# A change to a kernel

A Trainium2 kernel in raw Bass. Each change is traced through the code before it is run; then its result is given, and at the end why.

## The inputs

From the reference program:

~~~python
D_MODEL = 1024
BATCH = 1
SEQ = 256
DEPTH = 2
N_MIXERS = 2
N_HEADS = 4
QK_DIM = D_MODEL // (2 * N_HEADS)
V_DIM = D_MODEL // N_HEADS
CHUNK = 128
GATE_CAP = 15.0
CONV_WIDTH = 3
D_FF = 4 * D_MODEL
EPS = 1e-6
N_MLSTM_LAYERS = (DEPTH + 1) // 2
N_CONV_LAYERS = DEPTH // 2
QK_COLS = N_HEADS * QK_DIM
MLSTM_IN = 2 * QK_COLS + 2 * D_MODEL + 2 * N_HEADS
CONV_IN = 3 * D_MODEL
DEPTH_2 = 1
N_MEM = 256
D_MIX = D_MODEL
RET_WIDTH = D_MIX // 2
RET_HEADS = 4
RET_HEAD_DIM = RET_WIDTH // RET_HEADS
POOL_WIDTH = D_MIX - RET_WIDTH
POOL_WINDOWS = (2, 4, 8, 16)
POOL_GROUP = POOL_WIDTH // len(POOL_WINDOWS)
IN_COLS = 4 * RET_WIDTH + POOL_WIDTH
ROPE_BASE = 10000.0
XA_HEADS = 4
XA_HEAD_DIM = D_MODEL // XA_HEADS
D_FF_2 = ((8 * D_MODEL // 3 + 255) // 256) * 256
_drawn_inputs = setup_inputs
def setup_inputs(seed=0):
    out = dict(first_inputs(seed))
    for name, value in second_inputs(seed + 1).items():
        if name != "x":
            out[name + "_2"] = value
    return out
def setup_inputs(seed=0):
    import zlib
    import numpy as np
    out = dict(_drawn_inputs(seed))
    spreads = {}
    factors = {'mix_norm_g_2': 8.0,
     'ret_gn_g_2': 8.0,
     'pool_scale_2': 3.168,
     'xa_norm_g_2': 8.0,
     'mem_norm_g_2': 8.0,
     'ffn_norm_g_2': 8.0,
     'ffn_conv_b_2': 39.329}
    for name, (base, spread) in spreads.items():
        noise = np.random.default_rng([zlib.crc32(name.encode()), seed]).standard_normal(out[name].shape)
        drawn = base * np.exp(spread * noise) if base else spread * noise
        out[name] = __import__('jax').numpy.asarray(drawn.astype(out[name].dtype))
    for name, factor in factors.items():
        out[name] = (out[name] * factor).astype(out[name].dtype)
    return out
~~~

## The kernel

This version passes the check below. Parts that the changes do not touch are left out, as marked.

~~~python
import math
from contextlib import ExitStack
import numpy as np
import concourse.bass as bass
from concourse import mybir
P = 128
T = 256
TT = T // P
D = 1024
C = D // P
F1 = 4 * D
F2 = ((8 * D // 3 + 255) // 256) * 256
NH = 4
# ... lines 14 to 17 left out
XH = D // NH
# ... lines 19 to 23 left out
SLAB = 16 * P
HALF = SLAB // 2
RAW = 4
HL = 2
# ... lines 28 to 53 left out
NPAR = _c
FT = 2 * F2 // P
FC = F2 // P
NORMS = ["pre", "pre", "post", "pre", "post", "pre", "post", "pre", "post", "pre", "pre", "pre", "last"]
def build(nc, xT, memT, pos, weights, wgate, params, poolw, tri, mask, select, decay, freq, recount, out):
    f32, f32r, i32 = mybir.dt.float32, mybir.dt.float32r, mybir.dt.int32
    ALU, ACT, AX = mybir.AluOpType, mybir.ActivationFunctionType, mybir.AxisListType
    ctx = ExitStack()
    with ctx:
        place = [nc.sbuf_base + (-nc.sbuf_base) % 64]
        def sb(name, shape, dt, at=None):
            size = int(np.prod(shape[1:])) * 4
            if at is None:
                off = place[0]
                place[0] += (size + 31) // 32 * 32
            else:
                off = at[0]
                at[0] += (size + 31) // 32 * 32
            return nc.alloc_sbuf_tensor_at(name, list(shape), dt, offset=off)
# ... lines 73 to 79 stand in the diff
        memL = sb("memL", [P, C, T], f32r)
        memk = sb("memk", [P, C, T], f32)
# ... lines 82 to 98 stand in the diff
        squares = sb("squares", [P, 4, 2, T], f32, at)
        sq = [squares[:, i, :, :] for i in range(4)]
        end = at[0]
        at = [scratch]
        hrelu = [sb(f"hrelu{i}", [P, 2, T], f32, at) for i in range(2)]
        hsq = [sb(f"hsq{i}", [P, 2, T], f32, at) for i in range(2)]
        at = [scratch + C * T * 4]
        ang = sb("ang", [P, T], f32, at)
        turn = sb("turn", [P, T], f32, at)
        part = sb("part", [P, T], f32, at)
        at = [scratch]
        mem = sb("mem", [P, C, T], f32, at)
        at = [scratch]
# ... lines 112 to 117 left out
        at = [region]
# ... lines 119 to 126 left out
        at = [region]
# ... lines 128 to 166 left out
        at = [mixer]
# ... lines 168 to 174 left out
        at = [mixer]
# ... lines 176 to 183 left out
        ro = sb("ro", [P, NH, T], f32, at)
        rosq = sb("rosq", [P, NH, T], f32, at)
        at2 = [at[0]]
        rms8 = sb("rms8", [P, NH, TT], f32, at2)
        rr8 = sb("rr8", [P, NH, TT], f32, at2)
        poolwt = sb("poolwt", [P, NH, P], f32, at2)
        recountt = sb("recountt", [P, NH, 16], f32, at2)
        PADW = 16
        upl = [sb(f"upl{i}", [P, 2, PADW + T], f32, at2) for i in range(2)]
        sl = [sb(f"sl{i}", [P, PADW + T], f32, at2) for i in range(2)]
        assert at2[0] <= hidden_end, at2
        pooled, yret = ropc, rops
# ... lines 196 to 202 stand in the diff
        xp = [sb(f"xp{i}", [P, TT, T], f32, at) for i in range(2)]
        xpn = [sb(f"xpn{i}", [P, TT, T], f32, at) for i in range(2)]
        xpT = [sb(f"xpT{i}", [P, TT, T], f32, at) for i in range(2)]
        xmax = sb("xmax", [P, NH, TT], f32, at)
        xneg = sb("xneg", [P, NH, TT], f32, at)
        xsum = sb("xsum", [P, NH, TT], f32, at)
        xrec = sb("xrec", [P, NH, TT], f32, at)
        assert place[0] <= nc.sbuf_usable_end, (place, nc.sbuf_usable_end)
        po = [ctx.enter_context(nc.psum_tensor(f"po{i}", [P, 2, 512], f32)) for i in range(2)]
        pn = ctx.enter_context(nc.psum_tensor("pn", [P, 512], f32))
        pa = ctx.enter_context(nc.psum_tensor("pa", [P, 512], f32))
        pb = ctx.enter_context(nc.psum_tensor("pb", [P, 512], f32))
        pc = ctx.enter_context(nc.psum_tensor("pc", [P, 512], f32))
        bank_of = (pb, pc, pn, pa)
        s_raw = [sem(f"raw_loaded{i}") for i in range(RAW)]
        s_hi, s_lo = sem("weights_hi"), sem("weights_lo")
        s_slab = sem("slab_done")
        s_half = sem("first_half_done")
        s_first = sem("first_half_loaded")
        s_group = sem("glu_group_done")
        s_drain = {"A": sem("drained_act"), "V": sem("drained_dve")}
        s_par, s_cst, s_mem = sem("params_loaded"), sem("ident_and_wgates_loaded"), sem("memory_loaded")
        s_x = [sem(f"x_loaded{i}") for i in range(4)]
        s_set, s_causal = sem("constants_set"), sem("masks_loaded")
# ... lines 227 to 233 stand in the diff
        s_mixH, s_mix = sem("mix_hi"), sem("mix_ready")
        s_hs, s_hidH, s_hid = sem("hidden_squared"), sem("hidden_hi"), sem("hidden_ready")
        s_wgs, s_gates, s_gz, s_gt, s_gcap, s_sp = [sem("gates_" + n) for n in (
            "weights_gained", "multiplied", "biased", "tanh", "capped", "softplus")]
        s_cum, s_av, s_avT, s_mrow, s_mT, s_md, s_em = [sem("m_" + n) for n in (
            "log_sums", "a", "a_turned", "row_maxima", "maxima_turned", "minus_m", "exp_minus_m")]
        s_osig = sem("output_gate_sigmoid")
        s_S, s_darg, s_dexp, s_P, s_num, s_numk = [sem("head_" + n) for n in (
            "scores", "exponents", "decays", "probabilities", "numerator", "numerator_kept")]
        s_hms, s_hr, s_hn, s_hT, s_mixf = [sem("head_" + n) for n in ("mean_sq", "r", "normed", "turned", "gated")]
        s_u, s_cv, s_cf = [sem("conv_" + n) for n in ("input", "last_tap", "output")]
        s_pos, s_rc = sem("positions_loaded"), sem("retention_consts_loaded")
# ... lines 246 to 253 stand in the diff
        s_fc, s_fcd, s_fs, s_fh, s_fH, s_f = [sem("glu_" + n) for n in (
            "last_tap", "other_taps", "silu", "product", "hi", "ready")]
        s_gained = sem("output_gained")
        s_outv, s_outp, s_out = sem("output_ready_dve"), sem("output_ready_pool"), sem("output_stored")
        def col(name, i=0, n=1):
            return par[:, PCOL[name] + i:PCOL[name] + i + n]
        def over_pair(ap):
            return ap.rearrange("p (a t) -> p a t", a=1).to_broadcast([P, 2, T])
        def slot(g):
            return po[g % 2]
        def kept_before(norm):
            pre = sum(k == "pre" for k in NORMS[:norm])
# ... lines 266 to 279 left out
        def _(sp):
            sp.dma_start(x[:, 0:2, :], xT[:, 0:2, :]).then_inc(s_x[0], 16)
            sp.dma_start(par[:, :], params).then_inc(s_par, 16)
# ... lines 283 to 288 left out
            for dst, src in [(ident[:, :], tri[1, :, :]), (wg[:, :, :], wgate)]:
                sp.dma_start(dst, src).then_inc(s_cst, 16)
# ... lines 291 to 320 left out
        def _(pe):
# ... lines 322 to 327 left out
            def products(psum, n, w, k, aH, aL, ac, start, stop):
                wc = slice(k * 256 + n * P, k * 256 + (n + 1) * P)
                pe.matmul(psum[:, n, 0:T], wH[w][:, wc], aH[:, ac, :], start=start, stop=False)
                pe.matmul(psum[:, n, 0:T], wH[w][:, wc], aL[:, ac, :], start=False, stop=False)
                return pe.matmul(psum[:, n, 0:T], wL[w][:, wc], aH[:, ac, :], start=False, stop=stop)
            def slab(s, w, psum, aH, aL, c0=0, first=True, last=True, ready=None, between={}):
                for k in range(8):
# ... lines 335 to 338 left out
                    for n in range(2):
                        mm = products(psum, n, w, k, aH, aL, c0 + k, first and k == 0, last and k == 7)
                    if k == 3:
                        mm.then_inc(s_half, 1)
                    if k in between:
                        between[k]()
                mm.then_inc(s_slab, 1)
            def slab_by_token(s, w, psum, aH, aL, between={}):
                for k in range(8):
# ... lines 348 to 350 left out
                    for t in range(TT):
                        tc = slice(t * P, t * P + P)
                        pe.matmul(psum[:, t, 0:256], aH[:, k, tc], wH[w][:, wc], start=k == 0, stop=False)
                        pe.matmul(psum[:, t, 0:256], aL[:, k, tc], wH[w][:, wc], start=False, stop=False)
                        mm = pe.matmul(psum[:, t, 0:256], aH[:, k, tc], wL[w][:, wc], start=False, stop=k == 7)
                    if k == 3:
                        mm.then_inc(s_half, 1)
                    if k in between:
                        between[k]()
                mm.then_inc(s_slab, 1)
            def phase_slab(name, i, aH, aL, by_token=False, ready=None, between={}):
                s, g = SLAB0[name] + i, GROUP0[name] + i
                slot_free(g)
                if by_token:
                    slab_by_token(s, s % HL, slot(g), aH, aL, between)
                else:
                    slab(s, s % HL, slot(g), aH, aL, ready=ready, between=between)
            def fill(n, between={}):
                if n == 4:
                    pe.wait_ge(s_mm, 4)
                phase_slab(f"f{n}", 0, memH, memL, by_token=n >= 4, between=between)
            def norm_sums(n):
                if n:
                    pre, other = kept_before(n)
                    if NORMS[n - 1] == "pre":
                        pe.wait_ge(s_Rs, pre)
                    else:
                        pe.wait_ge(s_t, 4 * other)
                if n == 1:
                    pe.wait_ge(s_darg, NH)
                pe.wait_ge(s_sqa, squares_added(n + 1))
                pe.wait_ge(s_sq, 4 * n + 4)
                for t in range(TT):
                    tc = slice(t * P, t * P + P)
                    squared = [sq[0][:, 0, tc]]
                    if NORMS[n] != "pre":
                        squared += [sq[3][:, 0, tc], sq[3][:, 1, tc]]
                    for k, chunk in enumerate(squared):
# ... lines 389 to 397 stand in the diff
            def scores(h):
                bank, row = (pc, pn) if h % 2 else (pa, pb)
                if h == 1:
                    pe.wait_ge(s_md, 1)
                if h >= 2:
                    pe.wait_ge(s_P, h - 1)
                    pe.wait_ge(s_darg, h - 1)
                pe.matmul(bank[:, 0:T], kT[:, h, 0:P], qT[:, h, :], start=True, stop=True)
                pe.matmul(bank[:, T:T + P], kT[:, h, P:T], qT[:, h, P:T], start=True, stop=True)
                pe.matmul(row[:, 0:T], selt[:, h, :], mrow[0][:, P:P + T], start=True, stop=True).then_inc(s_S, 1)
            def numerator(h):
# ... lines 409 to 418 left out
            def turn_head(h):
# ... lines 420 to 424 left out
                for e in range(2):
                    for t in range(TT):
                        mm = pe.transpose(pn[:, e * T + t * P:e * T + t * P + P],
                                          hn[h % 2][:, t, e * P:(e + 1) * P], ident[:, :])
                mm.then_inc(s_hT, 1)
            def gates(t, chunks):
                pe.wait_ge(s_wgs, 1)
                for k in chunks:
                    mm = pe.matmul(pa[:, t * 8:t * 8 + 8], x[:, k, t * P:(t + 1) * P], wgs[:, k, :], start=k == 0, stop=k == C - 1)
                if t == TT - 1 and k == C - 1:
                    mm.then_inc(s_gates, 1)
            def log_sums():
# ... lines 437 to 441 left out
                pe.matmul(pa[:, NH:2 * NH], ones[:, :], softp[:, 0, :], start=False, stop=True).then_inc(s_cum, 1)
            def turn_a():
                pe.wait_ge(s_av, 1)
                for t in range(TT):
                    mm = pe.transpose(pb[0:NH, t * P:(t + 1) * P], av[:, t, :], ident[:, :])
                mm.then_inc(s_avT, 1)
            def turn_maxima():
                pe.wait_ge(s_mrow, 1)
                pe.wait_ge(s_Rs, 1)
                for t in range(TT):
                    mm = pe.transpose(pn[:, t * NH:(t + 1) * NH], mrow[0][:, P + t * P:P + (t + 1) * P], ident[0:NH, 0:NH])
                mm.then_inc(s_mT, 1)
# ... lines 454 to 458 left out
            for _ in range(14):
                pe.matmul(pn[:, 0:P], ones[:, :], ones[:, :], start=True, stop=True)
            phase_slab("qk", 0, xnH, xnL, ready=(s_xn, 0))
            phase_slab("qk", 1, xnH, xnL, between=norm(0) | {6: lambda: gates(0, range(4)), 7: lambda: gates(0, range(4, 8))})
            phase_slab("qk", 2, xnH, xnL, between={0: lambda: gates(1, range(4)), 1: lambda: gates(1, range(4, 8))})
            phase_slab("qk", 3, xnH, xnL, between={6: log_sums})
            phase_slab("v", 0, xnH, xnL, by_token=True, between={1: turn_a})
            phase_slab("v", 1, xnH, xnL, by_token=True, between={2: first_scores, 3: turn_maxima, 7: lambda: scores(1)})
            phase_slab("v", 2, xnH, xnL, by_token=True, between={4: lambda: scores(2)})
            phase_slab("v", 3, xnH, xnL, by_token=True, between={1: lambda: scores(3)})
            phase_slab("o", 0, xnH, xnL, between={0: lambda: numerator(0), 1: lambda: norm_sums(1), 5: lambda: norm_spread(1),
                                                  6: lambda: numerator(1)})
            phase_slab("o", 1, xnH, xnL, between={1: lambda: turn_head(0), 2: lambda: numerator(2), 6: lambda: turn_head(1),
                                                  7: lambda: numerator(3)})
            phase_slab("o", 2, xnH, xnL, between={5: lambda: turn_head(2)})
            phase_slab("o", 3, xnH, xnL, between={7: lambda: turn_head(3)})
            def fillers(names, n_norm):
                fill(names[0], {1: lambda: norm_sums(n_norm), 4: lambda: norm_spread(n_norm)})
                for n in names[1:]:
                    fill(n)
            def out_phase(name, mix0, names, n_norm, between={}):
                for i in range(4):
                    phase_slab(name, i, mixH, mixL, ready=(s_mix, mix0) if i == 0 else None, between=between if i == 0 else {})
                fillers(names, n_norm)
            def mlp(layer, feed, n_norm, names):
                up, down = f"up{layer}", f"down{layer}"
                s0, g0 = SLAB0[up], GROUP0[up]
                d0 = DRAIN[g0][1]
                for j in range(4):
                    phase_slab(up, j, xnH, xnL, ready=(s_xn, 4 * feed) if j == 0 else None,
                               between=norm(n_norm) if j == 1 else {})
                with pe.Fori(0, 3) as i:
                    for j in range(4):
                        pe.wait_ge(s_drain["V"], i * 4 + (d0 + 4 + j - 2))
                        slab(i * 4 + (s0 + 4 + j), (s0 + j) % HL, slot(g0 + j), xnH, xnL)
                s0, g0 = SLAB0[down], GROUP0[down]
                d0 = DRAIN[g0][1]
                with pe.Fori(0, 2) as i:
                    for j in range(2):
                        slot_free(g0 + j)
                        pe.wait_ge(s_drain["A"], i * 2 + (d0 + j - 2))
                        for kk in range(4):
                            b = s0 + 4 * j + kk
                            slab(i * 8 + b, b % HL, slot(g0 + j), hH, hL, c0=8 * kk, first=kk == 0, last=kk == 3,
                                 ready=(s_hid, 16 * layer + 4 * kk) if j == 0 else None)
                fillers(names, n_norm + 1)
# ... lines 505 to 510 left out
            def ret_scores(h):
# ... lines 512 to 514 left out
                bank = pc if h % 2 else pa
                pe.matmul(bank[:, 0:T], rk[:, h, 0:P], rq[:, h, :], start=True, stop=True)
                pe.matmul(bank[:, T:T + P], rk[:, h, P:T], rq[:, h, P:T], start=True, stop=True).then_inc(s_rS, 1)
            def ret_values(h):
# ... lines 519 to 526 left out
                bank = bank_of[h]
                pe.matmul(bank[:, 0:T], rv[:, 0, h * RH:(h + 1) * RH], rs[h][:, 0:T], start=True, stop=False)
                pe.matmul(bank[:, P:T], rv[:, 1, h * RH:(h + 1) * RH], rs[h][:, T:T + P], start=False, stop=True)\
                    .then_inc(s_rO, 1)
            def pool_product(j):
                pe.wait_ge(s_pool, j + 1)
                pe.wait_ge(s_rc, 48)
                if j:
                    pe.wait_ge(s_ro, 1)
                else:
                    pe.wait_ge(s_rs, 3)
                for e in range(2):
                    mm = pe.matmul((pb if j else pa)[:, e * T:(e + 1) * T], poolwt[:, 2 * j + e, :], pooled[:, e, :], start=True, stop=True)
                mm.then_inc(s_pw, 1)
            def head_squares():
                pe.wait_ge(s_ro, NH)
                for h in range(NH):
                    for t in range(TT):
                        mm = pe.matmul(pn[:, h * TT + t:h * TT + t + 1], rosq[:, h, t * P:(t + 1) * P], ones[:, 0:1],
# ... lines 546 to 555 stand in the diff
            phase_slab("ru", 0, xnH, xnL)
            phase_slab("ru", 1, xnH, xnL, between={4: lambda: ret_scores(0), 6: lambda: ret_scores(1)})
            phase_slab("rv", 0, xnH, xnL, by_token=True, between={1: lambda: ret_scores(2), 4: lambda: ret_scores(3)})
            phase_slab("rv", 1, xnH, xnL, by_token=True, between={5: lambda: pool_product(0)})
            phase_slab("rg", 0, xnH, xnL, between={2: lambda: ret_values(0), 3: lambda: ret_values(1), 4: lambda: ret_values(2),
                                                   5: lambda: ret_values(3)})
            phase_slab("rg", 1, xnH, xnL, between={0: lambda: pool_product(1), 1: head_squares, 5: lambda: head_spread(0),
                                                   6: lambda: (head_spread(1), head_spread(2)), 7: lambda: head_spread(3)})
            for i in range(4):
                phase_slab("out2", i, mixH, mixL, ready=(s_mix, 8) if i == 0 else None)
            def xa_scores(h):
                pe.wait_ge(s_drain["V"], DRAIN[GROUP0["wq"] + h][1])
                bank = pn if h % 2 else pa
# ... lines 569 to 574 left out
                for t in range(TT):
                    for c in range(2):
                        mm = pe.matmul(bank[:, t * T:(t + 1) * T], xq[h % 2][:, c, t * P:(t + 1) * P], memk[:, 2 * h + c, :],
                                       start=c == 0, stop=c == 1)
                mm.then_inc(s_xs, 1)
            def xa_turn(h):
# ... lines 581 to 583 left out
                for m in range(TT):
                    for t in range(TT):
                        mm = pe.transpose(pb[:, m * T + t * P:m * T + (t + 1) * P], xpn[h % 2][:, t, m * P:(m + 1) * P],
                                          ident[:, :])
                mm.then_inc(s_xT, 1)
            def xa_values(h):
# ... lines 590 to 593 left out
                for c in range(2):
                    for m in range(TT):
                        mm = pe.matmul(pc[:, c * T:(c + 1) * T], memv[:, m, h * XH + c * P:h * XH + (c + 1) * P],
                                       xpT[h % 2][:, m, :], start=m == 0, stop=m == 1)
                mm.then_inc(s_xo, 1)
# ... lines 599 to 603 left out
            fill(7, {1: lambda: xa_scores(3), 2: lambda: xa_values(1), 4: lambda: xa_turn(2), 6: lambda: xa_values(2)})
# ... lines 605 to 611 left out
            with pe.Fori(0, (FT // 2 - 2) // 4) as i:
                for j in range(4):
                    pe.wait_ge(s_drain["V"], i * 4 + (d0 + j))
                    slab(i * 4 + (s0 + 2 + j), (s0 + j) % HL, slot(g0 + j), xnH, xnL)
            s0, g0 = SLAB0["fdown"], GROUP0["fdown"]
            for g in range(4):
                slot_free(g0 + g)
                for k in range(FC):
                    for n in range(2):
# ... lines 621 to 626 left out
                        mm = products(slot(g0 + g), n, s % HL, at_ // 2, hH, hL, k, k == 0, k == FC - 1)
                        if at_ == 7:
                            mm.then_inc(s_half, 1)
                        elif at_ == 15:
                            mm.then_inc(s_slab, 1)
                        elif k == FC - 1 and n == 1:
                            mm.then_inc(s_group, 1)
            norm_sums(12)
            norm_spread(12)
        @block.scalar
        def _(act):
            def split(b, i=None, turns=0, halves=(0, 1)):
                if i is None and b >= SLABS:
                    return
                loaded = 16 * (b // RAW + 1)
                for half in halves:
                    if b == 0 and half == 0:
                        act.wait_ge(s_first, 16)
                    else:
                        act.wait_ge(s_raw[b % RAW], loaded if i is None else i * (16 * turns // RAW) + loaded)
                    if b >= HL:
                        act.wait_ge((s_half, s_slab)[half], b - 1 if i is None else i * turns + (b - 1))
                    hs = slice(half * HALF, (half + 1) * HALF)
                    act.activation(wH[b % HL][:, hs], raw[b % RAW][:, hs], ACT.Copy).then_inc(s_hi, 1)
# ... lines 651 to 664 left out
            def mem_pair(p):
                act.wait_ge(s_mem, 16)
                act.wait_ge(s_sum, 1)
# ... lines 668 to 670 left out
            def keep_R(n, dst):
                act.wait_ge(s_R, n + 1)
                act.activation(dst, pn[:, 128:128 + T], ACT.Copy).then_inc(s_Rs, 1)
# ... lines 674 to 676 left out
            def keep_values(name, i, dst, r, norm_done):
                psum = group(name, i)
                act.wait_ge(s_r, norm_done)
# ... lines 680 to 682 left out
            def keep_y(psum, g, gain):
                act.activation(squares[:, g, :, :], psum[:, :, 0:T], ACT.Square).then_inc(s_sq, 1)
                for e in range(2):
                    if isinstance(g, int):
                        dst, by = y[:, 2 * g + e, :], col(gain, 2 * g + e)
                    else:
                        dst, by = y[:, bass.ts(g * 2 + e, 1), :], par[:, bass.ts(g * 2 + (PCOL[gain] + e), 1)]
# ... lines 690 to 695 left out
            act.activation(warm[:, :], ones[:, 0:1], ACT.Square)
# ... lines 697 to 717 left out
            def keep_vx(h):
                keep_values("v", h, lambda t: vx[:, t, h, 0:VD], rtok, 1)
# ... lines 720 to 726 left out
            def keep_numerator(h):
# ... lines 728 to 732 left out
                for t, bank in enumerate((pc, pb)):
                    act.activation(num[h % 2][:, t, :], bank[:, 0:VD + 1], ACT.Copy)
                    k = act.activation(junk[:, :], bank[:, 0:VD], ACT.Square, accum_out=ssq[:, h, t:t + 1])
# ... lines 736 to 780 left out
            def boundary(filler, post, gain, value=None):
                nxt = SLAB0[filler] + 2
                if value is not None:
                    split(nxt)
                    fill_values(value)
                    nxt += 1
# ... lines 787 to 790 left out
                split(nxt, halves=(0,))
                feed_squares(2)
                feed_squares(3)
                split(nxt, halves=(1,))
            def fill_values(h):
                keep_values(f"f{4 + h}", 0, lambda t: memv[:, t, h * XH:(h + 1) * XH], rmem, 2)
            def mlp(layer, gain, n_norm):
# ... lines 798 to 808 left out
                for n in range(4):
                    split(s0 + n + 2)
                    if n == 0:
                        keep_R(n_norm, Rs[:, :])
# ... lines 813 to 873 left out
            def silu_g(i):
                act.wait_ge(s_drain["V"], DRAIN[GROUP0["rg"] + i][1])
                act.activation(rsg[:, 2 * i:2 * i + 2, :], rsg[:, 2 * i:2 * i + 2, :], ACT.Silu).then_inc(s_rsg, 1)
# ... lines 877 to 887 left out
            for i in range(2):
                split(u0 + i + 4)
                keep_values("rv", i, lambda t: rv[:, t, i * 256:(i + 1) * 256], rtok, 10)
# ... lines 891 to 897 left out
            mix_hi(ret_y[0][:, :, :], 2, (s_ry, 1))
            silu_g(1)
            mix_hi(ret_y[1][:, :, :], 3, (s_ry, 2))
# ... lines 901 to 905 left out
            def softmax(h):
# ... lines 907 to 909 left out
                bank = pn if h % 2 else pa
                for t in range(TT):
                    k = act.activation(xp[h % 2][:, t, :], bank[:, t * T:(t + 1) * T], ACT.Exp, scale=XH ** -0.5,
# ... lines 913 to 948 left out
            def taps(n, i=None):
# ... lines 950 to 957 left out
                for e in range(2):
                    t = 2 * n + e
                    if i is None:
                        w, b = par[:, wcol + t:wcol + t + 1], par[:, bcol + t:bcol + t + 1]
                    else:
                        w, b = par[:, bass.ts(i * 8 + (wcol + t), 1)], par[:, bass.ts(i * 8 + (bcol + t), 1)]
# ... lines 964 to 1004 left out
        def _(dve):
# ... lines 1006 to 1010 left out
            def split(b, i=None, turns=0, halves=(0, 1)):
                if i is None and b >= SLABS:
                    return
                for half in halves:
                    hs = slice(half * HALF, (half + 1) * HALF)
                    dve.wait_ge(s_hi, 2 * b + half + 1 if i is None else i * (2 * turns) + (2 * b + half + 1))
                    dve.tensor_tensor(wL[b % HL][:, hs], raw[b % RAW][:, hs], wH[b % HL][:, hs].bitcast(f32), ALU.subtract)\
                        .then_inc(s_lo, 1)
            def feed_pair(n, p, gain):
                for c in (2 * p, 2 * p + 1):
                    dve.wait_ge(s_xnH, C * n + c + 1)
                    k = dve.scalar_tensor_tensor(xnL[:, c, :], x[:, c, :], col(gain, c), xnH[:, c, :].bitcast(f32),
                                                 ALU.mult, ALU.subtract)
                k.then_inc(s_xn, 1)
            def mem_pair(p):
                for c in (2 * p, 2 * p + 1):
                    dve.wait_ge(s_mmH, c + 1)
                    k = dve.scalar_tensor_tensor(memL[:, c, :], mem[:, c, :], col("gmem", c), memH[:, c, :].bitcast(f32),
                                                 ALU.mult, ALU.subtract)
                k.then_inc(s_mm, 1)
# ... lines 1031 to 1042 stand in the diff
            def keep(name, i, dst, R=None):
                psum = group(name, i)
                dve.tensor_tensor(dst, psum[:, :, 0:T], over_pair(Rs[:, :] if R is None else R), ALU.mult)\
                    .then_inc(s_drain["V"], 1)
            def mix_lo(src, pair, n):
                dve.wait_ge(s_mixH, n + 1)
                dve.tensor_tensor(mixL[:, 2 * pair:2 * pair + 2, :], src, mixH[:, 2 * pair:2 * pair + 2, :].bitcast(f32),
                                  ALU.subtract).then_inc(s_mix, 1)
            dve.memset(ones[:, :], 1.0)
            dve.memset(minus_half[:, :], -0.5)
            dve.memset(mrow[0][:, 0:P], 0.0)
            dve.memset(mrow[1][:, 0:P], 0.0)
            dve.memset(vx[:, :, :, VD:VD + 1], 1.0).then_inc(s_set, 1)
            dve.wait_ge(s_par, 16)
            feed_pair(0, 0, "g00")
            split(0, halves=(0,))
            feed_pair(0, 1, "g00")
            split(0, halves=(1,))
            feed_pair(0, 2, "g00")
            feed_pair(0, 3, "g00")
            split(1)
# ... lines 1064 to 1070 stand in the diff
            split(2, halves=(1,))
            dve.wait_ge(s_Rs, 1)
            keep("qk", 0, qT[:, 0:2, :])
            split(3)
            dve.wait_ge(s_gates, 1)
            for t in range(TT):
                k = dve.scalar_tensor_tensor(gz[:, t, :], pa[:, t * 8:t * 8 + 8], rtok[:, t:t + 1], col("bgates", 0, 2 * NH),
                                             ALU.mult, ALU.add)
            k.then_inc(s_gz, 1)
            keep("qk", 1, qT[:, 2:4, :])
            dve.wait_ge(s_gt, 1)
            dve.tensor_scalar(gcap[:, :, :], gt[:, :, :], CAP, None, ALU.mult).then_inc(s_gcap, 1)
# ... lines 1083 to 1104 left out
            def exponents(h):
# ... lines 1106 to 1108 left out
                row = pn if h % 2 else pb
# ... lines 1110 to 1132 left out
            def gated(h):
# ... lines 1134 to 1137 left out
                for e in range(2):
                    k = dve.scalar_tensor_tensor(mixf[:, e, :], pn[:, e * T:(e + 1) * T], col("ghn", 2 * h + e),
# ... lines 1140 to 1150 left out
            dve.tensor_tensor(mdiff[:, :, :], nb[:, :, :], pn[:, 0:TT * NH].rearrange("p (t h) -> p t h", t=TT), ALU.subtract)\
                .then_inc(s_md, 1)
            probabilities(0)
            mem_pair(2)
            exponents(1)
            split(7)
            probabilities(1)
            mem_pair(3)
            exponents(2)
            split(8, halves=(0,))
            probabilities(2)
            split(8, halves=(1,))
            exponents(3)
# ... lines 1164 to 1170 stand in the diff
            normalise(1)
            gated(0)
            split(10, halves=(1,))
            mix_lo(mixf[:, :, :], 0, 0)
            normalise(2)
            keep_o(1)
            split(11, halves=(0,))
            gated(1)
            normalise(3)
            mix_lo(mixf[:, :, :], 1, 1)
            split(11, halves=(1,))
            keep_o(2)
            split(12, halves=(0,))
            gated(2)
            split(12, halves=(1,))
            mix_lo(mixf[:, :, :], 2, 2)
            keep_o(3)
            split(13, halves=(0,))
            gated(3)
            mix_lo(mixf[:, :, :], 3, 3)
            split(13, halves=(1,))
            def boundary(n, post, filler, feeds, gain, key):
                nxt = SLAB0[filler] + 1
# ... lines 1194 to 1206 stand in the diff
                    dve.tensor_tensor(ys, ys, over_pair(pn[:, 128:128 + T]), ALU.mult).then_inc(s_t, 1)
                def add(p):
                    dve.wait_ge(s_t, 4 * post + p + 1)
                    xs, ys = x[:, 2 * p:2 * p + 2, :], y[:, 2 * p:2 * p + 2, :]
                    dve.tensor_tensor(xs, xs, ys, ALU.add).then_inc(s_xaddV, 1)
                scale(0)
                add(0)
                scale(1)
                scale(2)
                feed_pair(feeds, 0, gain)
                scale(3)
                add(2)
                if two:
                    split(nxt + 1, halves=(1,))
                for p in (1, 2, 3):
                    feed_pair(feeds, p, gain)
                fill_keys(key)
                split(nxt + 2 if two else nxt + 1)
            def out_phase(name):
                for i in range(3):
                    split(SLAB0[name] + i + 2)
# ... lines 1228 to 1234 stand in the diff
                up, down = f"up{layer}", f"down{layer}"
                s0 = SLAB0[up]
                def hidden(n, i=None):
                    dve.wait_ge(s_hidH, 16 * layer + n + 1 if i is None else i * 4 + (16 * layer + n + 1))
                    hs = slice(2 * n, 2 * n + 2) if i is None else bass.ts(i * 4 + n, 2)
                    dve.tensor_tensor(hL[:, hs, :], hsq[n % 2][:, :, :], hH[:, hs, :].bitcast(f32), ALU.subtract)\
                        .then_inc(s_hid, 1)
                def relu(n, i=None):
                    dve.wait_ge(s_slab, s0 + n + 1 if i is None else i * 4 + (s0 + n + 1))
                    dve.scalar_tensor_tensor(hrelu[n % 2][:, :, :], slot(GROUP0[up] + n)[:, :, 0:T], 0.0, over_pair(Rs[:, :]),
                                             ALU.max, ALU.mult).then_inc(s_drain["V"], 1)
                norm_and_split(n_norm, s0 + 2)
# ... lines 1247 to 1313 left out
                dst = (rq if i < 2 else rk)[:, 2 * (i % 2):2 * (i % 2) + 2, :]
                keep("rq", i, dst)
                dve.wait_ge(s_drain["V"], DRAIN[GROUP0["rq"] + i][1])
                if i == 0:
                    dve.wait_ge(s_trigd, 2)
                else:
                    dve.wait_ge(s_rqk, i)
                dve.tensor_tensor(ropc[:, :, :], dst, over_pair(cost[:, :]), ALU.mult).then_inc(s_ropc, 1)
            def decayed(h):
                dve.wait_ge(s_rS, h + 1)
                dve.wait_ge(s_rc, 48)
# ... lines 1325 to 1336 stand in the diff
                for e in range(2):
                    k = dve.scalar_tensor_tensor(ro[:, 2 * hp + e, :], ro[:, 2 * hp + e, :], col("gret", 2 * hp + e),
                                                 bank[:, e * T:(e + 1) * T], ALU.mult, ALU.mult)
                k.then_inc(s_rscaled, 1)
            def ret_out(hp):
                dve.wait_ge(s_rscaled, hp + 1)
                dve.wait_ge(s_rsg, hp + 1)
                if hp == 0:
                    dve.wait_ge(s_mix, 10)
                dve.tensor_tensor(ret_y[hp][:, :, :], ro[:, 2 * hp:2 * hp + 2, :], rsg[:, 2 * hp:2 * hp + 2, :], ALU.mult)\
                    .then_inc(s_ry, 1)
# ... lines 1348 to 1354 left out
            keep("ru", 1, upl[1][:, :, PADW:])
            split(u0 + 4, halves=(0,))
            decayed(2)
            decayed(3)
            split(u0 + 4, halves=(1,))
            split(u0 + 5)
            split(u0 + 6, halves=(0,))
            mix_lo(yret[:, :, :], 0, 8)
            keep("rg", 0, rsg[:, 0:2, :])
            split(u0 + 6, halves=(1,))
            dve.wait_ge(s_rsum, 1)
# ... lines 1366 to 1374 stand in the diff
            keep("rg", 1, rsg[:, 2:4, :])
            mix_lo(ret_y[0][:, :, :], 2, 10)
            ret_out(1)
            mix_lo(ret_y[1][:, :, :], 3, 11)
            split(u0 + 7, halves=(0,))
            split(u0 + 7, halves=(1,))
            def residual(name, i):
                psum = group(name, i)
                dve.tensor_tensor(x[:, 2 * i:2 * i + 2, :], x[:, 2 * i:2 * i + 2, :], psum[:, :, 0:T], ALU.add)\
                    .then_inc(s_drain["V"], 1)
            for i in range(4):
# ... lines 1386 to 1388 left out
            def row_max(h):
                dve.wait_ge(s_xs, h + 1)
                bank = pn if h % 2 else pa
                for t in range(TT):
                    k = dve.reduce_max(xmax[:, h, t:t + 1], bank[:, t * T:(t + 1) * T], AX.X)
# ... lines 1394 to 1440 left out
            def scaled(n, i=None):
# ... lines 1442 to 1446 left out
            def convolve(n, i=None):
# ... lines 1448 to 1450 left out
                for tap in (1, 0):
                    for e in range(2):
                        t = PCOL["fw"] + tap * FT + 2 * n + e
                        w = par[:, t:t + 1] if i is None else par[:, bass.ts(i * 8 + t, 1)]
# ... lines 1455 to 1463 left out
            scaled(0)
            convolve(0)
            scaled(1)
            split(s0 + 3)
            convolve(1)
            with dve.Fori(0, (FT // 2 - 2) // 4) as i:
                for j in range(4):
                    scaled(2 + j, i)
                    split(s0 + 4 + j, i, 4)
                    convolve(2 + j, i)
            s0 = SLAB0["fdown"]
            for s in range(s0 + 2, SLABS + 2):
                split(s)
                for p in range(4):
                    if (44 * (p + 1) - 1) // 16 == s - 2 - s0:
                        dve.wait_ge(*group_done(p))
# ... lines 1480 to 1486 stand in the diff
                ys = y[:, 2 * p:2 * p + 2, :]
                dve.tensor_tensor(ys, ys, over_pair(Rs[:, :]), ALU.mult).then_inc(s_outv, 1)
        @block.gpsimd
        def _(pool):
            chain = [0]
            def link(instruction):
                chain[0] += 1
                instruction.then_inc(s_pch, 1)
                pool.wait_ge(s_pch, chain[0])
            def add_squares(n):
                for p in (1, 2):
# ... lines 1498 to 1508 left out
            def factor(n):
                r = rmem if n == 1 else rtok
                pool.wait_ge(s_ms, n + 1)
                pool.tensor_tensor(r[:, :], ms[:, :], minus_half[:, 0:TT], ALU.pow).then_inc(s_r, 1)
# ... lines 1513 to 1520 left out
            def angles():
# ... lines 1522 to 1526 left out
                pool.wait_ge(s_sum, 8)
# ... lines 1528 to 1546 left out
            for h in range(NH):
                pool.wait_ge(s_hms, h + 1)
                pool.tensor_tensor(hr[:, h, :], hms[:, h, :], minus_half[:, 0:TT], ALU.pow).then_inc(s_hr, 1)
# ... lines 1550 to 1580 left out
            pool.wait_ge(s_rms, 1)
            pool.tensor_tensor(rr8[:, :, :].rearrange("p h t -> p (h t)"), rms8[:, :, :].rearrange("p h t -> p (h t)"),
                               minus_half[:, :], ALU.pow).then_inc(s_rr, 1)
# ... lines 1584 to 1602 left out
def _slabs(w, by=8):
    k, n = w.shape
    a = w.reshape(k // (by * P), by, P, n // 256, 256).transpose(3, 0, 2, 1, 4)
    return a.reshape(-1, P, SLAB)
def _stream(w):
    k, n = w.shape
    a = w.reshape(k // P, P, n // 256, 2, P).transpose(2, 0, 3, 1, 4).reshape(-1, 16, P, P)
    return a.transpose(0, 2, 1, 3).reshape(-1, P, SLAB)
def _lay_out(v):
# ... lines 1612 to 1617 left out
    cin = np.stack([c, xh, b], axis=1).reshape(-1, P, SLAB)
# ... lines 1619 to 1622 left out
    weights = cat([
# ... lines 1624 to 1629 left out
        np.stack([gate, val], axis=1).reshape(-1, P, SLAB), _stream(f["ffn_w_down_2"][0])])
# ... lines 1631 to 1673 left out
~~~

## The check

Each version is built for the chip and then run in the instruction-level simulator with its race detector on. The run must end, and the outputs must be finite and agree with the reference within bounds. A version can fail by a data race, a semaphore race, a deadlock, NaN or inf, wrong values, a read of memory that it has not written, or a refusal by the build. The simulator fills memory that was never written with NaN and refuses most reads of bytes that still belong to an earlier tile.

## Change 1, to the kernel above

~~~diff
--- before.py
+++ after.py
@@ -73,7 +73,15 @@
         def sem(name):
             return ctx.enter_context(nc.semaphore(name))
         raw = [sb(f"raw{i}", [P, SLAB], f32) for i in range(RAW)]
+        wH = [sb(f"wH{i}", [P, SLAB], f32r) for i in range(HL)]
+        wL = [sb(f"wL{i}", [P, SLAB], f32r) for i in range(HL)]
         x = sb("x", [P, C, T], f32)
+        par = sb("par", [P, NPAR], f32)
+        warm = sb("warm", [P, 1], f32)
+        ms = sb("ms", [P, TT], f32)
+        minus_half = sb("minus_half", [P, 2 * NH], f32)
+        rtok = sb("rtok", [P, TT], f32)
+        rmem = sb("rmem", [P, TT], f32)
         xnH = sb("xnH", [P, C, T], f32r)
         xnL = sb("xnL", [P, C, T], f32r)
         memH = sb("memH", [P, C, T], f32r)
@@ -82,17 +90,9 @@
         memv = sb("memv", [P, TT, D], f32)
         ident = sb("ident", [P, P], f32)
         ones = sb("ones", [P, P], f32)
-        par = sb("par", [P, NPAR], f32)
-        warm = sb("warm", [P, 1], f32)
-        ms = sb("ms", [P, TT], f32)
-        minus_half = sb("minus_half", [P, 2 * NH], f32)
-        rtok = sb("rtok", [P, TT], f32)
-        rmem = sb("rmem", [P, TT], f32)
-        wH = [sb(f"wH{i}", [P, SLAB], f32r) for i in range(HL)]
-        wL = [sb(f"wL{i}", [P, SLAB], f32r) for i in range(HL)]
         Rs = sb("Rs", [P, T], f32)
         Rm = sb("Rm", [P, T], f32)
-        diag = sb("diag", [P, TT, P], f32)
+        spare = sb("spare", [P, TT, P], f32)
         scratch = place[0]
         at = [scratch]
         y = sb("y", [P, C, T], f32, at)
@@ -196,7 +196,6 @@
         ret_y = (yret, pooled)
         at = [scratch]
         rs = [sb(f"rs{i}", [P, T + P], f32, at) for i in range(NH)]
-        rdiag = [sb(f"rdiag{i}", [P, TT, P], f32, at) for i in range(2)]
         assert at[0] <= scratch + C * T * 4
         at = [mixer]
         xq = [sb(f"xq{i}", [P, 2, T], f32, at) for i in range(2)]
@@ -227,7 +226,7 @@
         s_xnH, s_xn = sem("xn_hi"), sem("xn_ready")
         s_mmH, s_mm = sem("memory_hi"), sem("memory_ready")
         s_sq, s_sqa = sem("squares"), sem("squares_added")
-        s_sum, s_ms, s_r, s_diag, s_R = sem("sumsq"), sem("mean_sq"), sem("r_ready"), sem("diag_ready"), sem("R_done")
+        s_sum, s_ms, s_r, s_R = sem("sumsq"), sem("mean_sq"), sem("r_ready"), sem("R_done")
         s_Rs = sem("R_kept")
         s_t, s_xadd, s_xaddV = sem("y_scaled"), sem("x_added_pool"), sem("x_added_dve")
         s_dch, s_ach, s_pch = sem("dve_chain"), sem("act_chain"), sem("pool_chain")
@@ -246,8 +245,8 @@
         s_trig, s_trigd = sem("angles_ready"), sem("sine_cosine")
         s_rot, s_ropc, s_rops, s_rqk = [sem("rotary_" + n) for n in ("halves_swapped", "cosine_part", "sine_part", "done")]
         s_rS, s_rs, s_rO, s_ro = [sem("ret_" + n) for n in ("scores", "decayed", "output", "output_kept")]
-        s_rsum, s_rms, s_rr, s_rdiag, s_rR, s_rscaled, s_rsg, s_ry = [sem("ret_" + n) for n in (
-            "sumsq", "mean_sq", "r", "diag", "R", "scaled", "gate_silu", "gated")]
+        s_rsum, s_rms, s_rr, s_rR, s_rscaled, s_rsg, s_ry = [sem("ret_" + n) for n in (
+            "sumsq", "mean_sq", "r", "R", "scaled", "gate_silu", "gated")]
         s_pool, s_pw, s_pf = [sem("pool_" + n) for n in ("means", "multiplied", "scaled")]
         s_xs, s_xneg, s_xe, s_xpn, s_xT, s_xpT, s_xo = [sem("xa_" + n) for n in (
             "scores", "minus_max", "exp", "normed", "turned", "turned_kept", "output")]
@@ -389,9 +388,11 @@
                         mm = pe.matmul(pn[:, t:t + 1], chunk, ones[:, 0:1], start=k == 0, stop=k == len(squared) - 1)
                 mm.then_inc(s_sum, 1)
             def norm_spread(n):
-                pe.wait_ge(s_diag, n + 1)
+                pe.wait_ge(s_r, n + 1)
+                r = rmem if n == 1 else rtok
                 for t in range(TT):
-                    mm = pe.matmul(pn[:, 128 + t * P:128 + (t + 1) * P], ones[:, :], diag[:, t, :], start=True, stop=True)
+                    mm = pe.matmul(pn[:, 128 + t * P:128 + (t + 1) * P], r[:, t:t + 1].to_broadcast([P, P]), ident[:, :],
+                                   start=True, stop=True)
                 mm.then_inc(s_R, 1)
             def norm(n):
                 return {2: lambda: norm_sums(n), 5: lambda: norm_spread(n)}
@@ -546,10 +547,11 @@
                                        start=True, stop=True)
                 mm.then_inc(s_rsum, 1)
             def head_spread(h):
-                pe.wait_ge(s_rdiag, h + 1)
+                pe.wait_ge(s_rr, 1)
                 bank, c = pc if h >= 2 else pa, h % 2 * T
                 for t in range(TT):
-                    mm = pe.matmul(bank[:, c + t * P:c + (t + 1) * P], ones[:, :], rdiag[h % 2][:, t, :], start=True, stop=True)
+                    mm = pe.matmul(bank[:, c + t * P:c + (t + 1) * P], rr8[:, h, t:t + 1].to_broadcast([P, P]), ident[:, :],
+                                   start=True, stop=True)
                 mm.then_inc(s_rR, 1)
             for i in range(4):
                 phase_slab("rq", i, xnH, xnL, ready=(s_xn, 16) if i == 0 else None, between=norm(9) if i == 1 else {})
@@ -1031,12 +1033,6 @@
             def mean_square(n):
                 dve.wait_ge(s_sum, n + 1)
                 dve.tensor_scalar(ms[:, :], pn[:, 0:TT], 1.0 / D, EPS, ALU.mult, ALU.add).then_inc(s_ms, 1)
-            def diagonal(n):
-                r = rmem if n == 1 else rtok
-                dve.wait_ge(s_r, n + 1)
-                for t in range(TT):
-                    k = dve.tensor_scalar(diag[:, t, :], ident[:, :], r[:, t:t + 1], None, ALU.mult)
-                k.then_inc(s_diag, 1)
             def group(name, i):
                 dve.wait_ge(s_slab, SLAB0[name] + i + 1)
                 return slot(GROUP0[name] + i)
@@ -1064,7 +1060,6 @@
             mean_square(0)
             split(2, halves=(0,))
             dve.wait_ge(s_cst, 32)
-            diagonal(0)
             dve.tensor_tensor(wgs[:, :, :], wg[:, :, :],
                               col("g00", 0, C).rearrange("p (c o) -> p c o", o=1).to_broadcast([P, C, 2 * NH]), ALU.mult)\
                 .then_inc(s_wgs, 1)
@@ -1164,7 +1159,6 @@
             probabilities(3)
             mean_square(1)
             split(9)
-            diagonal(1)
             normalise(0)
             keep_o(0)
             split(10, halves=(0,))
@@ -1194,13 +1188,9 @@
                 two = nxt == SLAB0[f"f{key}"]
                 split(nxt, halves=(0,))
                 mean_square(n)
+                split(nxt, halves=(1,))
                 if two:
-                    split(nxt, halves=(1,))
-                    diagonal(n)
                     split(nxt + 1, halves=(0,))
-                else:
-                    diagonal(n)
-                    split(nxt, halves=(1,))
                 dve.wait_ge(s_R, n + 1)
                 def scale(p):
                     ys = y[:, 2 * p:2 * p + 2, :]
@@ -1228,7 +1218,6 @@
             def norm_and_split(n, s):
                 mean_square(n)
                 split(s, halves=(0,))
-                diagonal(n)
                 split(s, halves=(1,))
                 dve.wait_ge(s_Rs, kept_before(n)[0] + 1)
             def mlp(layer, n_norm):
@@ -1325,12 +1314,6 @@
                 bank = pc if h % 2 else pa
                 dve.tensor_tensor(rs[h][:, 0:T], bank[:, 0:T], decayt[:, h, :], ALU.mult)
                 dve.tensor_tensor(rs[h][:, T:T + P], bank[:, T:T + P], decayt[:, h, 0:P], ALU.mult).then_inc(s_rs, 1)
-            def ret_diagonal(h):
-                if h >= 2:
-                    dve.wait_ge(s_rR, h - 1)
-                for t in range(TT):
-                    k = dve.tensor_scalar(rdiag[h % 2][:, t, :], ident[:, :], rr8[:, h, t:t + 1], None, ALU.mult)
-                k.then_inc(s_rdiag, 1)
             def ret_scaled(hp):
                 bank = pc if hp else pa
                 dve.wait_ge(s_rR, 2 * hp + 2)
@@ -1366,9 +1349,6 @@
             dve.tensor_scalar(rms8[:, :, :], pn[:, 0:NH * TT].rearrange("p (h t) -> p h t", h=NH), 1.0 / RH, EPS, ALU.mult,
                               ALU.add).then_inc(s_rms, 1)
             mix_lo(yret[:, :, :], 1, 9)
-            dve.wait_ge(s_rr, 1)
-            for h in range(NH):
-                ret_diagonal(h)
             ret_scaled(0)
             ret_out(0)
             ret_scaled(1)
@@ -1480,7 +1460,6 @@
                         xs = x[:, 2 * p:2 * p + 2, :]
                         dve.tensor_tensor(xs, xs, slot(GROUP0["fdown"] + p)[:, :, 0:T], ALU.add).then_inc(s_drain["V"], 1)
             mean_square(12)
-            diagonal(12)
             dve.wait_ge(s_Rs, kept_before(13)[0] + 1)
             for p in range(3):
                 dve.wait_ge(s_gained, p + 1)
~~~

### Trace

1. The hunks in order:
- Allocation: `wH`, `wL`, `par`, `warm`, `ms`, `minus_half`, `rtok`, `rmem` move up in SBUF, and `diag` becomes `spare`, same shape.
- `rdiag` is dropped from the scratch overlay behind `rs`.
- Semaphores `s_diag` and `s_rdiag` go.
- `norm_spread(n)`: waits `s_r >= n+1`. Its stationary operand is `r[:, t:t+1]` broadcast to [128,128], its moving operand `ident`, and its output `pn[:, 128:384]`.
- `head_spread(h)`: waits `s_rr >= 1`. Stationary `rr8[:, h, t:t+1]` broadcast, moving `ident`, output in `pa` or `pc`.
- DVE: `diagonal` and its calls for 0, 1, the boundaries, `norm_and_split` and 12 go.
- DVE: the boundary's splits are rewritten without the `else` branch, in the same order. `ret_diagonal` and `dve.wait_ge(s_rr, 1)` go.

2. Arithmetic. Before, out[m,n] = sum over k of 1 * ident[k,n]*r[k] = r[n]. Now it is sum over k of r[k]*ident[k,n] = r[n]. For t=1 the columns are 256:384, as before. The same holds for `rr8` with c = 0 or 256. The values agree.

3. Operand rules. Both operands are f32 in SBUF, dim 0 steps one partition, and the free step is 0 with count 128. The Trainium skill's SBUF page takes partitions from dim 0 and treats later dims as element steps, so a zero step encodes. The output is 128 fp32 columns in one bank. Fast weight load is off for fp32, so its column-step constraint does not enter. Nothing in the printed lines makes this a build refusal.

4. Layout. The same sizes are summed in another order, each rounded to 32 bytes, so `scratch` stays at the same offset: `spare` keeps the 1024 bytes of `diag`. The names at `scratch` are unchanged, and dropping `rdiag` only shortens an overlay. Space closes.

5. Does `norm_spread` still start after `mean_square` has read `pn[:, 0:2]`? The chain is `mean_square` -> `s_ms` n+1, then pool `factor`: `pool.wait_ge(s_ms, n + 1)` -> `s_r` n+1, then PE `pe.wait_ge(s_r, n + 1)`. PE cannot write bank `pn` while DVE reads it there. Ordered.

6. The removed `diagonal(n)` also carried `dve.wait_ge(s_r, n + 1)`. Two things could have rested on it.
- `ms` overwritten by `mean_square(n+1)` while pool reads it: DVE waits `s_sum >= n+2`, raised by PE in `norm_sums(n+1)`, issued after `norm_spread(n)` passed `s_r >= n+1`. For n=0: `s_sum` 2 follows `s_r` 1. Closed.
- DVE reading `rtok` for `gz`: `dve.wait_ge(s_Rs, 1)` precedes it; `keep_R(0)` waits `s_R` 1, and PE raised that after `s_r` 1. Closed.

7. New read of `rtok`/`rmem` by PE against the next `factor`. For n=2, pool writes `rtok` after `s_ms` 3, which needs `s_sum` 3 from matmuls issued after `norm_spread(0)`. The TensorE page states that matmuls complete in program order, so the old read is over. `rmem` is written only for n=1.

8. Who wrote `ident` before PE first reads it? It is the second operand of the new matmul. It is filled by `sp.dma_start(dst, src).then_inc(s_cst, 16)`, together with `wg`, so both are in at 32. In the old code DVE ran `dve.wait_ge(s_cst, 32)` and then `diagonal(0)`, and PE's wait on `s_diag` inherited that. The first new read is `norm_spread(0)`, at k=5 of `phase_slab("qk", 1, ...)`.

9. What has PE waited for by then?
- `s_r >= 1`: pool after `s_ms` 1, raised by `mean_square(0)`. The DVE order is `mean_square(0)`, `split(2, halves=(0,))`, `dve.wait_ge(s_cst, 32)`, `wgs`. So `s_ms` 1 is raised before the `s_cst` wait and does not carry it.
- Slab 1's weights: `split(1)` stands earlier in DVE order still.
- `norm_sums(0)`: `s_sq` 4 and `s_sqa`, which are about squares of x.
- `gates(0, ...)` waits `s_wgs`, which does follow the `s_cst` wait, but it sits at k=6, one step after the spread at k=5.
No printed PE wait before k=5 covers the ident DMA.

10. Could the DMA's place in the SP queue help? It is issued after x's first part and `par`. The DMA page says completion is not FIFO per issuing engine, and that only the full semaphore count shows that data landed. Slab 0 or 1 or an x piece landing says nothing about `ident`. Lines 322 to 327, 335 to 338 and 454 to 458 of the PE block are left out, as are pool lines around `factor`; a wait on `s_cst` there would close this. The old program needed none, because `s_diag`, `s_wgs` and later `s_av` all came downstream of DVE's wait. No added wait appears in the diff. The pair stands open: a DMA write of `ident` against a PE read of all 128 columns.

11. Later uses. `norm_spread(1)` follows `gates`, whose `s_wgs` carries `s_cst` 32, so only n=0 is exposed. `turn_a` is likewise later.

12. `head_spread(0)` writes `pa` sooner. The banks last held ret_values outputs: `bank_of[3]` is `pa`, `bank_of[1]` is `pc`. `head_squares` waits `s_ro >= NH` before the spreads, so all four are kept. `pool_product(1)` uses `pb`, which the spreads do not touch. `s_rr` 1 follows `s_rms` 1, so `rr8` is written whole.

13. DVE's removed `s_rr` wait: `ret_scaled(0)` waits `s_rR >= 2`, raised by PE after `s_rr` 1. `ret_scaled(1)` waits 4. With `s_rdiag` gone no wait names a missing increment, and no cycle forms: PE needs `s_r` or `s_rr` from pool, pool needs `s_ms` or `s_rms` from DVE, and DVE raises those before it waits on `s_R` or `s_rR`.

14. Boundary with `two`: the order is now half 0, `mean_square`, half 1, next half 0. Otherwise it is half 0, `mean_square`, half 1. Each `s_lo` still rises in slab order.

15. Weighing: arithmetic, banks, write-after-read pairs and counts close. The open item is the first `ident` read at k=5 of slab 1, with `s_cst` waited only by DVE after `s_ms` 1. A race detector would be expected to report that pair even if the bytes land in time. The doubt is an unseen PE or pool wait. The forecast is a data race.

Verdict before the run: it fails with a data race (chance of passing: 30 in 100).

### Result

The version failed with a data race.

~~~text
RaceCondition: Single-core race (core 0)
READ(ident_70) without proper synchronization with prior op WRITE(ident_70) that updates ident_and_wgates_loaded to 16, but this READ only waited on ident_and_wgates_loaded >= 0. The prior op is SDMA packets on HWDGE queue of SP (qSPDynamicHW) engines 0,1,2,3,4,5,6,7,8,9,10,11,12,13,14,15 (#8 on engine 0).
Prior Instruction I-188 :  SP DMACopy out=[dt.float32@ident_70_set:[[128, 128], [1, 128]]] in=[dt.float32@in_tri_set+16384:[[128, 128], [1, 128]]] queue=qSPDynamicHW mode=Copy oob_is_err=True cce_op=AluOpType.bypass single_packet=False ant_dge_precooked=True  update:S[ident_and_wgates_loaded]+=16
Current Instruction I-441 :  PE Matmult wait:S[r_ready]>=1 out=[dt.float32@pn_set+128:[[512, 128], [1, 128]]] in=[dt.float32@ident_70_set:[[128, 128], [1, 128]], dt.float32@rtok_62_set:[[2, 128], [0, 128]]] start_tensor_calc=True stop_tensor_calc=True tile_size=(128, 128) tile_position=(0, 0) 
~~~

## Trying a fix

Steps 8 to 10 found this fault. I-441 is the `norm_spread(0)` matmul, which waited `S[r_ready]>=1` and reads `ident_70`; I-188 is the SP copy that updates `ident_and_wgates_loaded` by 16. PE itself needs the full count, 32, since two copies share that semaphore.

~~~diff
--- before.py
+++ after.py
@@ -389,4 +389,6 @@
                 mm.then_inc(s_sum, 1)
             def norm_spread(n):
+                if n == 0:
+                    pe.wait_ge(s_cst, 32)
                 pe.wait_ge(s_r, n + 1)
                 r = rmem if n == 1 else rtok
~~~

The wait for 32 covers both copies on `s_cst`, so every later PE read of `ident` is ordered too. DVE already waits for the same 32, and the copies are issued on SP, where lines 283 to 288 are left out; a deadlock is unlikely. Steps 6, 7, 12 and 13 close the other removed orders. The remaining risk is a second fault behind the first, such as a broadcast stationary operand refused later or a left-out reader. Chance of passing: 85 in 100.

The patched version passed the check.

The run confirms the race is gone and shows no second fault; the patched version was not run on a chip. It cures the fault. Waiting for 32 also waits for `wg`, which the shared semaphore makes unavoidable, and the change stays whole. "PE itself needs the full count" is too strict: DVE's `dve.wait_ge(s_cst, 32)` moved ahead of `mean_square(0)` would likely carry the order through `s_ms` and `s_r`; that was not run.

## Why change 1 failed

The deciding rule is from the Trainium skill's DMA page: only the full semaphore count shows that the data landed, and completion is not FIFO per issuing engine. Before the change, DVE's wait on `s_cst` stood ahead of `diagonal(0)`, and PE inherited it through `s_diag`. On a chip nothing orders the read after the load either, so a late load would give wrong spread values (not run).

The trace in hindsight. The forecast of a data race was right. Steps 8 and 9 decided it. The message's `>= 0` settles the doubt of step 10: no left-out line on PE or pool carries the wait. Steps 9 and 10 rested on those unseen lines, and step 10 said so. The recounts hold: two DMAs of 16 make 32, and the output columns are 128:256 and 256:384. The patched version clears the removed `rdiag` waits and the broadcast operands of steps 3, 12 and 13 in the simulator.

To carry over. When a removed intermediate step makes another engine read DMA-loaded data directly, list the load waits that the removed step's semaphore carried, and check that the first new read still comes after one, on its own engine or through a chain of semaphores.
